# A change to a kernel

A Trainium2 kernel in raw Bass. Each change is traced through the code before it is run; then its result is given, and at the end why.

## The inputs

From the reference program:

~~~python
D_MODEL = 1024
BATCH = 1
SEQ = 256
DEPTH = 2
N_A_LAYERS = (DEPTH + 1) // 2
N_B_LAYERS = DEPTH // 2
DIFF_HEAD_DIM = 64
DIFF_V_DIM = 2 * DIFF_HEAD_DIM
DIFF_HEADS = D_MODEL // DIFF_V_DIM
MOBA_HEAD_DIM = 64
MOBA_HEADS = D_MODEL // MOBA_HEAD_DIM
MOBA_BLOCK = 256
MOBA_TOPK = 3
D_FF = 4 * D_MODEL
REL_BUCKETS = 32
REL_MAX_DIST = 128
REL_HEADS = 2 * DIFF_HEADS
Q_BLOCK = 128
DEEPNORM_ALPHA = (2 * DEPTH) ** 0.25
DEEPNORM_BETA = (8 * DEPTH) ** -0.25
LN_EPS = 1e-5
DEPTH_2 = 1
RET_HEADS = 4
RET_DK = 256
RET_DV = 256
RET_CHUNK = 128
MLA_HEADS = 8
MLA_NOPE = 128
MLA_ROPE = 64
MLA_V = 128
MLA_Q_LORA = 384
MLA_KV_LORA = 256
ATTN_BLOCK = 128
ROPE_THETA = 10000.0
N_GROUPS = 4
EXPERTS_PER_GROUP = 8
TOP_K = 2
D_EXPERT = 256
EPS = 1e-6
RET_QK_W = RET_HEADS * RET_DK
RET_V_W = RET_HEADS * RET_DV
MLA_V_W = MLA_HEADS * MLA_V
SPLITS = [RET_QK_W, RET_QK_W, RET_V_W, RET_V_W, MLA_Q_LORA, MLA_KV_LORA, MLA_ROPE, D_MODEL, D_MODEL]
IN_W = sum(SPLITS)
def setup_inputs(seed=0):
    out = dict(first_inputs(seed))
    for name, value in second_inputs(seed + 1).items():
        if name != "x":
            out[name + "_2"] = value
    return out
def setup_inputs(seed=0):
    import zlib
    import numpy as np
    out = dict(_drawn_inputs(seed))
    spreads = {}
    factors = {'lam_a': 8.0,
     'subln_a': 7.066,
     'b_ada_2': 2.784,
     'norm1_2': 6.261,
     'norm2_2': 4.839,
     'q_norm_2': 8.0,
     'kv_norm_2': 8.0,
     'b_grp_2': 6.046,
     'b_exp_2': 5.93,
     'final_norm_2': 2.834}
    for name, (base, spread) in spreads.items():
        noise = np.random.default_rng([zlib.crc32(name.encode()), seed]).standard_normal(out[name].shape)
        drawn = base * np.exp(spread * noise) if base else spread * noise
        out[name] = __import__('jax').numpy.asarray(drawn.astype(out[name].dtype))
    for name, factor in factors.items():
        out[name] = (out[name] * factor).astype(out[name].dtype)
    return out
~~~

## The kernel

This version passes the check below. Parts that the changes do not touch are left out, as marked.

~~~python
import math
from contextlib import ExitStack
import numpy as np
import concourse.bass as bass
from concourse import mybir
D = 1024
KT = D // 128
SEQ = 256
QT = SEQ // 128
D_FF = 4096
PAIRS = D_FF // 256
RING = 4
# ... lines 13 to 18 left out
EXPERTS = 32
SLOTS = 32
ROUNDS = SEQ // SLOTS
QUADS = EXPERTS // 4
CHUNKS = ROUNDS * QUADS
# ... lines 24 to 26 left out
EPS = 1e-6
# ... lines 28 to 80 left out
def program(nc, A):
# ... lines 82 to 84 left out
    with ctx:
        def sb(name, shape, dt=f32):
            return ctx.enter_context(nc.sbuf_tensor(name, shape, dt))
# ... lines 88 to 98 left out
        h_tm = sb("h_tm", [128, QT, D])
# ... lines 100 to 107 left out
        q_t = sb("q_t", [128, KT, SEQ])
# ... lines 109 to 111 left out
        mod = sb("mod", [128, 6144])
        stage = sb("stage", [128, 2, 1024])
        rows = sb("rows", [128, 2, 1024])
        rows_g, rows_b = rows[:, 0, :], rows[:, 1, :]
        pe_rope = rows[:, :, :].rearrange("p a b -> p (a b)")[:, 0:1536].rearrange("p (a t) -> p a t", a=6)
        late_mask = rows[:, 1, 512:896]
        with nc.sbuf_tensor("chunk_tabs", [128, 8 + 72], i32) as chunk_tabs:
            tabs = chunk_tabs
# ... lines 120 to 128 left out
        st6 = sb("st6", [128, 8, 2, 6])
        mv = sb("mv", [128, 8, 2])
        sv = sb("sv", [128, 8])
        sr = sb("sr", [128, 8])
        rstd = sb("rstd", [128, 8])
# ... lines 134 to 149 left out
        bias = big[:, 0:4096].rearrange("p (h k) -> p h k", h=16)
# ... lines 151 to 168 left out
        def carve(part, *dims):
            size = math.prod(dims)
# ... lines 171 to 180 left out
        hid_e = carve(0, 256)
        silu_e = carve(0, 256)
        turned = carve(0, 512)
        y_hi, y_lo = (x_lo[:, 4 * i:4 * i + 4, :].rearrange("p (a b) t -> p a (b t)", a=2) for i in range(2))
        place_t = hid_hi[:, 0, 0, :]
        w3_first = [stage[:, :, :].rearrange("p a b -> p (a b)"), mod[:, 0:2048], big[:, 0:2048], big[:, 2048:4096]]
        w2_slots = [big[:, 4096:6144], v_tm[:, :, :].rearrange("p a b -> p (a b)"), mod[:, 2048:4096],
                    o_tm[:, :, :].rearrange("p a b -> p (a b)")]
        upto = carve(1, QUADS, QUADS)
        steps_of = carve(1, QUADS, ROUNDS)
# ... lines 191 to 194 left out
        passed = mod[:, 4096:4672].rearrange("p (i s) -> p i s", s=QUADS)
        w3_other = [(q_t[:, :, :].rearrange("p a b -> p (a b)"),), (h_tm[:, :, :].rearrange("p a b -> p (a b)"),),
                   (rows[:, :, :].rearrange("p a b -> p (a b)"),), (mod[:, 4096:5120], w3_half[:, :])]
# ... lines 198 to 204 left out
        gates, picked, posn = (carve(1, QT, EXPERTS) for _ in range(3))
        w_rt = carve(1, KT, 36)
        now = sb("now", [128, 8])
        gate_now = sb("gate_now", [128, 8])
# ... lines 209 to 214 stand in the diff
            return [(slice(4 * half, 4 * half + 4), slice(q * 128, (q + 1) * 128)) for half in range(2)
                    for q in range(QT)]
        def halves_of_tiles():
            return [(slice(4 * half, 4 * half + 4), slice(q * 128, (q + 1) * 128)) for q in range(QT)
# ... lines 219 to 221 left out
        def head_banks(c):
            return pp[:, :, :] if c >= 6 else acc[:, 2 * (c % 2):2 * (c % 2) + 2, :]
        def head_bank(c, m):
            return head_banks(c)[:, m, :]
        acc = ctx.enter_context(nc.psum_tensor("acc", [128, 4, 512], f32))
        pp = ctx.enter_context(nc.psum_tensor("pp", [128, 2, 512], f32))
        tp = ctx.enter_context(nc.psum_tensor("tp", [128, 2, 512], f32))
        ret_bank = [acc[:, i, :] for i in (0, 2, 1, 3)]
        up_bank, turn_bank, y_bank = pp[:, 0, :], pp[:, 1, :], (tp[:, 0, :], tp[:, 1, :])
        def sem(name):
            return ctx.enter_context(nc.semaphore(name))
# ... lines 233 to 236 left out
        S = {n: sem(n) for n in """
            w_used half_used hi_ready lo_ready xf_ready x_split xh_ready part_ready tile_ready sq_done late_in mask_in consts_in x_in relb_in vec_in lam_in onehot_in rowsg_in rowsb_in small_in badd_in
            relb_set vecrow_set bias_mm bias_copied bias_dram bias_in vec_mm vec_done
            tp_ready tp_done tp_split v_done q_done k_done sc_ready nmax_ready exp_done attw_ready o_ready o_done
            oms_done osq_ready osq_rstd o_scaled ln_stat ln_rstd ln_out h_done relu_done hid_ready
            dve_chain pool_chain lam_ready lam_exp c_silu ada_step ada_done mod_mm mod_done modc_done
            lat_copied lat_stat lat_rstd lat_done rq_done rk_done uqr_in ukv_in ukv_used kpe_done uq_ready uq_done vmla_done
# ... lines 244 to 251 stand in the diff
            return w[kt * 128:(kt + 2) * 128, cols].rearrange("(k p) n -> p k n", p=128)
        def w_cols(w, cols):
            return w[:, cols].rearrange("(k p) n -> p k n", p=128)
        def raw_half(b, k):
# ... lines 256 to 278 left out
        def _(sp):
            def load(b, src, at=0):
                n = src.shape[1] * src.shape[2]
                if b >= RING:
                    old = b - RING
                    if is_split(old):
                        sp.wait_ge(S["lo_ready"], half_index(old, 1) + 1)
                    else:
                        sp.wait_ge(S["w_used"], whole_index(old) + 1)
                dst = ring[:, slot_of(b), 0:n].rearrange("p (k n) -> p k n", k=src.shape[1])
                sp.dma_start(dst, src).then_inc(w_full[slot_of(b)], 16)
            def cols(a, n):
                return slice(a, a + n)
            sp.dma_start(consts[:, :], A["consts"]).then_inc(S["consts_in"], 16)
            sp.dma_start(h_tm[:, :, :], A["x"][0, :, :].rearrange("(q p) n -> p q n", p=128)).then_inc(S["x_in"], 16)
            for layer in range(2):
# ... lines 295 to 314 left out
                for j in range(PAIRS):
# ... lines 316 to 318 left out
                    if layer == 1 and j == 4:
                        for x in range(2):
                            sp.dma_start(ukv[x], A["w_ukv_2"][0, 128 * x:128 * x + 128, :]).then_inc(S["ukv_in"], 16)
# ... lines 322 to 339 left out
            w2 = A["w2_2"][0, :, :, :, :].rearrange("g e (p k) n -> (g e) p k n", p=128)
            def load_part(dst, src, done):
                sp.dma_start(dst.rearrange("p (k n) -> p k n", k=src.shape[1]), src).then_inc(done, 16)
# ... lines 343 to 351 left out
            for b, w, c in ((B_RV, w_in, 2048), (B_RG, w_in, 3072), (B_GR, w_in, 4800), (B_GM, w_in, 5824),
                            (B_RO, A["w_ret_o_2"][0, :, :], 0), (B_MO, A["w_mla_o_2"][0, :, :], 0)):
                for i in range(4):
                    half, k = divmod(i, 2)
                    load(b + i, w[512 * k:512 * k + 512, cols(c + 512 * half, 512)].rearrange("(k p) n -> p k n", p=128))
                    if b + i == B_GR + 1:
                        sp.wait_ge(S["st_ready"], 4)
                        load_w3(0, 0)
                    elif b + i == B_RO + 2:
                        sp.wait_ge(S["yret_ready"], QT)
                        load_w3(0, 2)
                    elif b + i == B_MO + 1:
                        sp.wait_ge(S["xh_ready"], 20)
                        load_w3(0, 1)
            for i in range(4):
                load(B_WO + i, w_row_tiles(A["w_out_2"][0, :, :], 2 * i, cols(0, D)))
                if i == 1:
                    sp.wait_ge(S["ret_merged"], 2 * QT)
                    load_w3(0, 3)
            sp.wait_ge(S["mla_merged"], 2 * QT)
            load_w2(0, 0)
            for i in range(4):
                sp.wait_ge(S["lo_ready"], half_index(B_WO + i, 1) + 1)
                load_w1(0, slot_of(B_WO + i))
            sp.wait_ge(S["half_used"], half_index(B_WO + 3, 1) + 1)
# ... lines 377 to 379 left out
            sp.wait_ge(S["u_done"], QT)
            sp.wait_ge(S["lg_ready"], 1)
# ... lines 382 to 385 left out
            sp.wait_ge(S["tables_done"], 1)
            load_w3(1, 3)
            sp.wait_ge(S["res_in"], 1)
            load_w3(1, 1)
            sp.wait_ge(S["trips_ready"], 1)
            for s in range(1, QUADS):
                done = sp.value_load(tabs[0:1, s - 1:s], min_val=1, max_val=CHUNKS)
                if s + 1 < QUADS:
                    sp.wait_ge(S["w1_used"], done)
                    for e in range(4):
                        load_w1(s + 1, e)
                sp.wait_ge(S["w2_used"], done)
                if s + 1 < QUADS:
                    for e in range(4):
                        load_w2(s, e)
# ... lines 401 to 418 stand in the diff
        def _(pool):
            n = [0]
            def link(ins):
                n[0] += 1
                ins.then_inc(S["pool_chain"], 1)
# ... lines 424 to 433 left out
            pool.dma_start(lam_rows, bass.AP(A["lam_a"].tensor, 0, [[0, 128], [1, 256]])).then_inc(S["lam_in"], 16)
# ... lines 435 to 439 left out
            link(pool.memset(mod[:, :], 0.0))
            pool.dma_start(mod[0:1, :], A["b_ada_2"]).then_inc(S["badd_in"], 16)
            pool.wait_ge(S["bias_dram"], 16)
            t = A["bias_dram"].tensor
            for a in range(GROUPS):
                src = bass.AP(t, 127 + (512 - RUN) * a, [[512 - 1, RUN], [COPIES * 512, 16], [1, 256]])
                pool.dma_start(bias[RUN * a:RUN * a + RUN, :, :], src).then_inc(S["bias_in"], 16)
# ... lines 447 to 481 left out
            pool.memset(turned, 0.0).then_inc(S["turned_done"], 1)
            pool.wait_ge(S["turned_done"], 1)
# ... lines 484 to 486 left out
            pool.tensor_copy(y_lo[:, 0, :], turned).then_inc(S["y0_low"], 1)
            pool.tensor_copy(y_lo[:, 1, :], turned).then_inc(S["y1_low"], 1)
        @block.tensor
        def _(pe):
# ... lines 491 to 669 left out
            def attention(layer):
# ... lines 671 to 711 left out
                def heads(g, count):
                    if layer == 0:
                        pe.wait_ge(S["o_scaled"], count)
# ... lines 715 to 1075 left out
            def gather(half):
                for j in range(4):
                    f = slice(512 * half + 128 * j, 512 * half + 128 * j + 128)
                    for q in range(QT):
                        last = pe.matmul(y_bank[half][:, 128 * j:128 * j + 128], u_tm[:, q, f], sel[:, q, :],
                                         start=(q == 0), stop=(q == 1))
                last.then_inc(S["xe_ready"], 1)
            busy(1, tp[:, 0, :])
            pe.wait_ge(S["u_done"], QT)
            pe.wait_ge(S["sel_ready"], 1)
            gather(0)
# ... lines 1087 to 1098 stand in the diff
                        last = pe.matmul(up_bank[32 * e:32 * e + 32, 256 * part:256 * part + 256],
                                         xe[:, kt, 32 * e:32 * e + 32], weight(e, slice(256 * kt, 256 * kt + 256)),
                                         start=(kt == 0), stop=(kt == KT - 1))
                return last
            def turn_chunk(i):
                pe.wait_ge(S["gsel_ready"], i + 1)
                pe.wait_ge(S["hid_done"], i + 1)
                for f in range(2):
                    pe.transpose(turn_bank[:, 128 * f:128 * f + 128], hid_e[:, 128 * f:128 * f + 128], ident)
                for q in range(QT):
                    last = pe.transpose(turn_bank[:, 256 + 128 * q:384 + 128 * q], gsel[:, q, :], ident)
                last.then_inc(S["turn_ready"], 1)
            def down_part(half, f):
                for e in range(4):
                    last = pe.matmul(y_bank[half][32 * e:32 * e + 32, :],
                                     turned[:, 128 * f + 32 * e:128 * f + 32 * e + 32],
                                     w2_slots[e][:, 1024 * f + 512 * half:1024 * f + 512 * half + 512],
# ... lines 1116 to 1122 left out
            chunks = 0
            for s in range(QUADS):
                begun, chunks = chunks, pe.value_load(tabs[0:1, s:s + 1], min_val=s + 1, max_val=CHUNKS)
                pe.wait_ge(w1_in[s % 2], 64 * (s // 2 + 1))
                with pe.Fori(begun, chunks) as i:
                    pe.wait_ge(S["xe_done"], i * 2 + 2)
                    up(0, lambda e, cols: w1_slots[:, 4 * (s % 2) + e, cols]).then_inc(S["w1_used"], 1)
                    pe.wait_ge(w3_in[s % 2], (80 if s % 2 else 64) * (s // 2 + 1))
                    up(1, lambda e, cols: third(s, e, cols)).then_inc(S["w3_used"], 1)
                    pe.wait_ge(S["sel_ready"], i + 2)
                    pe.wait_ge(S["y0_low"], i + 1)
                    gather(0)
                    combine(0)
                    pe.wait_ge(S["y1_low"], i + 1)
                    combine(1)
                    turn_chunk(i)
                    gather(1)
                    pe.wait_ge(S["w2_full"], 64 * s + 64)
                    pe.wait_ge(S["turned_done"], i + 2)
                    if s + 1 < QUADS:
                        pe.wait_ge(S["xe_done"], i * 2 + 3)
                        for f in range(2):
                            last = down_part(0, f)
                        last.then_inc(S["y0_ready"], 1)
                        pe.wait_ge(S["xe_done"], i * 2 + 4)
                        for f in range(2):
                            last = down_part(1, f)
                        last.then_inc(S["w2_used"], 1)
                    else:
                        pe.wait_ge(S["xe_done"], i * 2 + 4)
                        for half in range(2):
# ... lines 1154 to 1165 stand in the diff
            def copied(dsts, scales=None, shifts=None):
                g = groups[0]
                groups[0] += 1
                act.wait_ge(S["tp_ready"], g + 1)
                off = 0
                for i, dst in enumerate(dsts):
# ... lines 1172 to 1175 left out
                    if scales is None:
                        last = act.activation(dst, src, ACT.Copy)
                    elif shifts is None:
                        last = act.activation(dst, src, ACT.Identity, scale=scales[i])
                    else:
                        last = act.activation(dst, src, ACT.Identity, scale=scales[i], bias=shifts[i])
                    off += n
                last.then_inc(S["tp_done"], 1)
            def to_feature_major(dst, scale=None, shift=None, fast=True):
                for q in range(QT):
                    for half in range(2):
                        fs = range(4 * half, 4 * half + 4)
                        if scale is None:
                            copied([dst[:, 4 * half:4 * half + 4, q * 128:(q + 1) * 128]])
                        else:
                            copied([dst[:, f, q * 128:(q + 1) * 128] for f in fs], [scale(f) for f in fs],
                                   None if shift is None else [shift(f) for f in fs])
# ... lines 1193 to 1218 left out
            def high_part(b, k):
# ... lines 1220 to 1225 left out
                act.activation(shaped(high_half(b, k), raw), raw, ACT.Copy).then_inc(S["hi_ready"], 1)
# ... lines 1227 to 1240 left out
            act.activation(bias_rows, pp[0:16, 0, :], ACT.Copy).then_inc(S["bias_copied"], 1)
            high(B_ATT[0] + 1)
            def exps(n, b):
                act.wait_ge(S["nmax_ready"], n + 1)
                for m in range(2):
                    for q in range(QT):
                        cols = slice(0, 128) if q == 0 else slice(128, 384)
                        last = act.activation(prob[:, b, m, cols], prob[:, b, m, cols], ACT.Exp,
                                              bias=nmax[:, b, 2 * q + m:2 * q + m + 1],
                                              accum_out=esum[:, b, 2 * q + m:2 * q + m + 1])
                last.then_inc(S["exp_done"], 1)
            def attention(layer):
                b = B_ATT[layer]
                high(b + 2, n=2)
                if layer == 0:
                    act.wait_ge(S["vec_mm"], 1)
                    act.activation(vec[:, :], pp[:, 1, 0:128], ACT.Copy).then_inc(S["vec_done"], 1)
# ... lines 1258 to 1281 left out
                def squares(c):
                    if layer == 0:
                        act.wait_ge(S["o_done"], c + 1)
                        for q in range(QT):
                            last = act.activation(lam_rows[:, 128 * q:128 * q + 128],
                                                  o_tm[:, q, 128 * c:128 * c + 128], ACT.Square,
                                                  accum_out=head_ms[:, q, c:c + 1])
# ... lines 1289 to 1292 left out
                def heads_root(first, last, count):
                    if layer == 0:
                        act.wait_ge(S["osq_ready"], count)
                        act.activation(head_rstd[:, :, first:last], head_ms[:, :, first:last], ACT.Sqrt)\
                            .then_inc(S["osq_rstd"], 1)
                scale = lam_s[:, 1:2] if layer == 0 else None
# ... lines 1299 to 1338 left out
            def norm_root(i, q):
                act.wait_ge(S["ln_stat"], QT * i + q + 1)
                act.activation(rstd[:, q:q + 1], sr[:, q:q + 1], ACT.Sqrt).then_inc(S["ln_rstd"], 1)
# ... lines 1342 to 1369 left out
            def half_out(half, dst, function, done):
                for q in range(QT):
                    act.activation(dst[:, q, 512 * half:512 * half + 512], acc[:, 2 * q + half, :], function)\
                        .then_inc(done, 1)
# ... lines 1374 to 1376 left out
            def mod_rows(part):
                for half in range(2):
                    at = 2048 + 1024 * part + 512 * half
                    act.wait_ge(S["mod_mm"], 2 * part + half + 2)
                    act.activation(mod[:, at:at + 512], pp[:, half, :], ACT.Copy).then_inc(S["mod_done"], 1)
# ... lines 1382 to 1388 left out
            def mixer_root(q):
                act.wait_ge(S["r_stat"], q + 1)
                act.activation(rstd[:, 2 + q:3 + q], sr[:, 2 + q:3 + q], ACT.Sqrt).then_inc(S["r_rstd"], 1)
# ... lines 1392 to 1399 left out
            act.wait_ge(S["r_rstd"], 1)
            act.activation(o_tm[:, 0, :], h_tm[:, 0, :], ACT.Identity, scale=rstd[:, 2:3]).then_inc(S["r_row0"], 1)
# ... lines 1402 to 1418 left out
            act.activation(rstd[:, 0:4], sr[:, 0:4], ACT.Sqrt).then_inc(S["lat_rstd"], 1)
# ... lines 1420 to 1426 left out
            for pair in range(4):
                act.wait_ge(S["uq_ready"], pair + 1)
                act.activation(qn_t[:, 2 * pair:2 * pair + 2, :].rearrange("p a b -> p (a b)"), pp[:, pair % 2, :],
                               ACT.Copy).then_inc(S["uq_done"], 1)
            act.wait_ge(S["uq_done"], 6)
            for pair in range(4):
                act.wait_ge(S["uq_ready"], 6 + pair + 1)
                act.activation(kn_t[:, 2 * pair:2 * pair + 2, :].rearrange("p a b -> p (a b)"), pp[:, pair % 2, :],
                               ACT.Copy).then_inc(S["uq_done"], 1)
# ... lines 1436 to 1462 left out
            for h in range(4):
                act.wait_ge(S["y_ready"], h + 1)
                act.activation(o_tm[:, :, 256 * h:256 * h + 256], ret_bank[h].rearrange("p (a b) -> p a b", a=2),
                               ACT.Copy).then_inc(S["y_done"], 1)
            act.wait_ge(S["hn_stat"], 1)
            act.activation(rstd[:, :], sr[:, :], ACT.Sqrt).then_inc(S["hn_rstd"], 1)
# ... lines 1469 to 1509 left out
            def router_root(q):
                act.wait_ge(S["r_stat"], 2 + q + 1)
                act.activation(rstd[:, q:q + 1], sr[:, q:q + 1], ACT.Sqrt).then_inc(S["r_rstd"], 1)
            def router_turned(q):
                for half in range(2):
                    copied([q_t[:, 4 * half:4 * half + 4, q * 128:(q + 1) * 128]])
            act.activation(warm[:, :], rstd[:, 0:1], ACT.Sqrt)
# ... lines 1517 to 1520 left out
            act.activation(modc[:, 0, :], acc[:, 0, 0:8], ACT.Copy).then_inc(S["cols_done"], 1)
# ... lines 1522 to 1525 left out
            act.activation(brow[0:1, 0:36], acc[0:1, 1, 0:36], ACT.Copy).then_inc(S["crow_done"], 1)
            act.wait_ge(S["crow_mm"], 2)
            act.activation(lg_shift, pp[:, 0, 64:100], ACT.Copy).then_inc(S["crow_done"], 1)
            act.wait_ge(S["lg_max"], 1)
            for q in range(QT):
                last = act.activation(group_exp[:, q, :], lg_groups[:, q, :], ACT.Exp, bias=group_top[:, q:q + 1],
                                      accum_out=group_sum[:, q:q + 1])
# ... lines 1533 to 1535 left out
            def take_gathered(half):
                act.activation(xe[:, 4 * half:4 * half + 4, 0:128], y_bank[half].rearrange("p (a b) -> p a b", a=4),
                               ACT.Copy).then_inc(S["xe_done"], 1)
            for half in range(2):
                act.wait_ge(S["xe_ready"], half + 1)
# ... lines 1541 to 1555 stand in the diff
                act.activation(y_hi[:, 0, :].rearrange("p (a b) -> p a b", a=4), y_f[0], ACT.Copy)\
                    .then_inc(S["y0_done"], 1)
# ... lines 1558 to 1567 stand in the diff
            def link(ins):
                n[0] += 1
                ins.then_inc(S["dve_chain"], 1)
                dve.wait_ge(S["dve_chain"], n[0])
            def column(name, i=0):
# ... lines 1573 to 1579 left out
            def split_plain(scale=None, parts=None, count=4, out=x_pair, order=halves_of_tiles()):
                at = plain[0] % 4
                for place in (order[at:at + count] if parts is None else map(quarter, parts)):
# ... lines 1583 to 1587 left out
                    if scale is None:
                        last = dve.tensor_tensor(lo, src, hi, ALU.subtract)
                    else:
                        last = dve.scalar_tensor_tensor(lo, src, scale, hi, ALU.mult, ALU.subtract)
# ... lines 1592 to 1650 left out
            def attention(layer):
# ... lines 1652 to 1661 left out
                def second(c):
                    b = c % 2
                    dve.wait_ge(S["exp_done"], 8 * layer + c + 1)
                    if layer == 1:
                        dve.reciprocal(rsum[:, b, :], esum[:, b, :]).then_inc(S["attw_ready"], 1)
# ... lines 1667 to 1696 left out
                if layer == 0:
# ... lines 1698 to 1700 left out
                    dve.tensor_reduce(lam_s[:, 0:2], lam_t[:, :, :], AX.X, ALU.add).then_inc(S["lam_ready"], 1)
# ... lines 1702 to 1709 left out
                def heads_stat(first, last):
                    if layer == 0:
# ... lines 1712 to 1714 left out
                        dve.reciprocal(ms, ms).then_inc(S["osq_ready"], 1)
                def heads_scale(first, last, count):
                    if layer == 0:
                        dve.wait_ge(S["osq_rstd"], count)
                        for q in range(QT):
                            o3 = o_tm[:, q, 128 * first:128 * last].rearrange("p (h d) -> p h d", d=128)
                            r = head_rstd[:, q, first:last].unsqueeze(2).to_broadcast([128, last - first, 128])
                            ins = dve.tensor_tensor(o3, o3, r, ALU.mult)
                        ins.then_inc(S["o_scaled"], 1)
                scale = lam_s[:, 1:2] if layer == 0 else None
# ... lines 1725 to 1762 left out
            def gain_rows(count):
                dve.wait_ge(S["rowsg_in"], 16 * count)
                dve.wait_ge(S["rowsb_in"], 16 * count)
# ... lines 1766 to 1771 left out
                dve.wait_ge(S["h_done"], count)
            def row_stats(q, src, eps, done, rms=False):
# ... lines 1774 to 1783 left out
                dve.reciprocal(sr[:, q:q + 1], sv[:, q:q + 1]).then_inc(done, 1)
# ... lines 1785 to 1796 left out
            def tile_stat(q):
                link(dve.bn_aggr(mv[:, q, :], st6[:, q, :, :].rearrange("p a b -> p (a b)")))
                link(dve.tensor_scalar(sv[:, q:q + 1], mv[:, q, 1:2], LN_EPS, None, ALU.add))
                dve.reciprocal(sr[:, q:q + 1], sv[:, q:q + 1]).then_inc(S["ln_stat"], 1)
# ... lines 1801 to 1859 left out
            def last_norm(q):
# ... lines 1861 to 1863 left out
                dve.scalar_tensor_tensor(h_tm[:, q, :], o_tm[:, q, :], rstd[:, q:q + 1], rows_b,
                                         ALU.mult, ALU.add).then_inc(S["rows_ready"], 1)
# ... lines 1866 to 1871 left out
            def mixer_stat(q):
# ... lines 1873 to 1875 left out
                dve.reciprocal(sr[:, 2 + q:3 + q], sv[:, at]).then_inc(S["r_stat"], 1)
# ... lines 1877 to 1890 left out
            dve.wait_ge(S["r_rstd"], 2)
            dve.tensor_scalar(o_tm[:, 1, :], h_tm[:, 1, :], rstd[:, 3:4], None, ALU.mult).then_inc(S["r_out"], 1)
            split_input(3)
            low(B_C + 1, n=5)
            def rotate(out1, out2, bank, cos, sin, done, count, tmp):
# ... lines 1896 to 1901 left out
                dve.tensor_tensor(out2, a[:, 1, :], b[:, 0, :], ALU.add).then_inc(done, 1)
                dve.wait_ge(done, count)
# ... lines 1904 to 1917 left out
            dve.reciprocal(sr[:, 0:4], sv[:, 0:4]).then_inc(S["lat_stat"], 1)
# ... lines 1919 to 1940 left out
            def second(c):
                dve.wait_ge(S["exp_done"], 16 + c + 1)
                dve.reciprocal(rsum[:, c % 2, :], esum[:, c % 2, :]).then_inc(S["attw_ready"], 1)
# ... lines 1944 to 1998 left out
            dve.reciprocal(sr[:, :], sv[:, :]).then_inc(S["hn_stat"], 1)
# ... lines 2000 to 2055 left out
            def residual(q):
                bank = acc[:, 2 * q:2 * q + 2, :].rearrange("p a b -> p (a b)")
                link(dve.tensor_tensor(o_tm[:, q, :], bank, mod[:, 2048:3072], ALU.mult))
                dve.tensor_tensor(h_tm[:, q, :], h_tm[:, q, :], o_tm[:, q, :], ALU.add).then_inc(S["res_ready"], 1)
# ... lines 2060 to 2064 left out
            def scale(q):
                dve.wait_ge(S["res_ready"], q + 1)
                dve.tensor_tensor(o_tm[:, q, :], h_tm[:, q, :], mod[:, 4096:5120], ALU.mult).then_inc(S["m_ready"], 1)
            def shift(q):
                by_row, by_tile = "p (j k) -> p j k", "p (k j) -> p j k"
                dve.wait_ge(S["m_ready"], q + 1)
                dve.wait_ge(S["r_rstd"], 2 + q + 1)
                dve.scalar_tensor_tensor(u_tm[:, q, :].rearrange(by_tile, k=KT), o_tm[:, q, :].rearrange(by_row, k=KT),
                                         rstd[:, q:q + 1], mod[:, 3072:4096].rearrange(by_row, k=KT),
                                         ALU.mult, ALU.add).then_inc(S["u_done"], 1)
            def router_stat(q):
# ... lines 2076 to 2078 left out
                dve.reciprocal(sr[:, q:q + 1], sv[:, at]).then_inc(S["r_stat"], 1)
# ... lines 2080 to 2137 left out
            def select():
                dve.tensor_tensor(by_slot(sel), iota[:, 1:SLOTS + 1].unsqueeze(1).to_broadcast([128, 8, SLOTS]),
                                  now[:, :].unsqueeze(2).to_broadcast([128, 8, SLOTS]), ALU.is_equal)\
                    .then_inc(S["sel_ready"], 1)
# ... lines 2142 to 2148 left out
            link(dve.scalar_tensor_tensor(steps_of, most.unsqueeze(2).to_broadcast([128, QUADS, ROUNDS]), 1.0,
                                          limits.unsqueeze(1).to_broadcast([128, QUADS, ROUNDS]), ALU.max, ALU.is_gt))
            link(dve.tensor_reduce(counts, steps_of, AX.X, ALU.add))
            link(dve.tensor_tensor(steps_of, upto, counts.unsqueeze(1).to_broadcast([128, QUADS, QUADS]), ALU.mult))
            ends, quad_f = tabs_f[:, 0:8], tabs_f[:, 8:80]
            link(dve.tensor_reduce(ends, steps_of, AX.X, ALU.add))
            every_end = ends.unsqueeze(1).to_broadcast([128, 72, QUADS])
            link(dve.tensor_tensor(passed, iota.unsqueeze(2).to_broadcast([128, 72, QUADS]), every_end, ALU.is_ge))
            link(dve.tensor_reduce(quad_f, passed, AX.X, ALU.add))
            link(dve.tensor_scalar(quad_f, quad_f, float(QUADS - 1), None, ALU.min))
            dve.tensor_copy(tabs[:, :], tabs_f).then_inc(S["trips_ready"], 1)
            link(dve.tensor_tensor(passed, passed, every_end, ALU.mult))
            link(dve.tensor_reduce(base_f, passed, AX.X, ALU.max))
            dve.tensor_tensor(shift_f, iota, base_f, ALU.subtract).then_inc(S["tables_done"], 1)
            dve.wait_ge(S["tables_done"], 1)
# ... lines 2164 to 2166 left out
            dve.reciprocal(group_sum, group_sum)
            link(dve.tensor_scalar(first_gate, ratio, 1.0, None, ALU.add))
            dve.tensor_tensor(group_one, group_one, of_tiles(group_sum), ALU.mult)
            link(dve.reciprocal(first_gate, first_gate))
            link(dve.tensor_tensor(first_gate, first_gate, chosen, ALU.mult))
            link(dve.tensor_tensor(second_gate, first_gate, ratio, ALU.mult))
            dve.tensor_tensor(first_at, first_at, of_groups(first_gate), ALU.mult)
            link(dve.tensor_tensor(second_at, second_at, of_groups(second_gate), ALU.mult))
            link(dve.tensor_tensor(gates.rearrange(of_expert, e=8), first_at, second_at, ALU.add))
            link(dve.tensor_copy(of_tile(gate_now), gates[:, :, 0:4]))
# ... lines 2177 to 2188 stand in the diff
                    .then_inc(S["dve_chain"], 1)
# ... lines 2190 to 2238 stand in the diff
    t = {"ident": np.eye(128, dtype=f)}
    pos = np.arange(SEQ, dtype=f)
    def rope(dim, copies):
        inv = (f(10000.0) ** (-np.arange(0, dim, 2, dtype=f) / f(dim))).astype(f)
        angle = pos[None, :] * inv[:, None]
# ... lines 2244 to 2285 left out
~~~

## The check

Each version is built for the chip and then run in the instruction-level simulator with its race detector on. The run must end, and the outputs must be finite and agree with the reference within bounds. A version can fail by a data race, a semaphore race, a deadlock, NaN or inf, wrong values, a read of memory that it has not written, or a refusal by the build. The simulator fills memory that was never written with NaN and refuses most reads of bytes that still belong to an earlier tile. The race detector takes semaphore waits and drains, with what follows from them, as order. Queue order serves between TensorE's matmuls and transposes, except in the row-tile case below; on another engine it does not order a compute instruction's write after an earlier compute instruction's read, whatever the distance. It also counts as data races, when nothing orders them, two engines on one PSUM bank and 32-partition quadrant, reads included; two matmuls from different row tiles of one tiling mode into one bank and quadrant; and two Pool instructions in which different Q7 cores both read or both write the same 16 partitions, the cores being counted from each operand's start partition. A wait on an engine's compute instruction covers its earlier compute instructions. Most reads of SBUF or PSUM bytes last written under another tensor's name are refused, padding included.

## Change 1, to the kernel above

~~~diff
--- before.py
+++ after.py
@@ -209,6 +209,8 @@
         slot_gate = sb("slot_gate", [128, 1])
         warm = sb("warm", [128, 1])
         squares = scr[:, 0, 0:1024]
+        places = turned[:, 256:512]
+        squares_f = q_t[:, :, :].rearrange("p (n a) b -> p n (a b)", a=2)
         y_f = [k_t[:, 4 * half:4 * half + 4, 128:256] for half in range(2)]
         x_pair = x_hi, x_lo
         def tiles_of_halves():
@@ -244,8 +246,8 @@
             rv_done sret_ready st_ready y_ready y_done hn_stat hn_rstd rg_done gr_done yret_ready ret_merged gm_done
             mla_taken mla_merged out_stored out_ready
             r_stat r_rstd rows_ready r_row0 r_out res_ready m_ready sq2_done u_done cols_mm cols_done crow_mm crow_done lg_ready lg_max lg_exp lg_m2 lg_e2 mask_ready pos_ready trips_ready
-            sel_ready gsel_ready xe_ready xe_done w1_used res_in tables_done w3_used w2_used w2_full w2_rest gain_in silu_done hid_done turn_ready turned_done y0_ready y0_scaled y1_scaled y0_done y1_done y0_low y1_low
-            sums_ready final_chain
+            sel_ready gsel_ready xe_ready xe_done w1_used res_in tables_done w3_used w2_used w2_full w2_rest w2_last gain_in silu_done hid_done turn_ready turned_done y0_ready y0_scaled y1_scaled y0_done y1_done y0_low y1_low
+            sums_ready squared root_ready places_set gained out_scaled
             """.split()}
         block = ctx.enter_context(nc.Block())
         def w_row_tiles(w, kt, cols):
@@ -401,18 +403,18 @@
                     sp.wait_ge(S["w3_used"], done)
                     for e in range(4):
                         load_w3(s + 1, e)
-            for f in range(2):
+            for f, at, size, done in ((0, 0, 1024, "w2_full"), (1, 0, 512, "w2_rest"), (1, 512, 512, "w2_last")):
                 for e in range(4):
-                    load_part(w2_slots[e][:, 1024 * f:1024 * f + 1024], w2[4 * QUADS - 4 + e, :, f:f + 1, :],
-                              S["w2_rest" if f else "w2_full"])
+                    load_part(w2_slots[e][:, 1024 * f + at:1024 * f + at + size],
+                              w2[4 * QUADS - 4 + e, :, f:f + 1, at:at + size], S[done])
             done = sp.value_load(tabs[0:1, QUADS - 1:QUADS], min_val=QUADS, max_val=CHUNKS)
             sp.wait_ge(S["w3_used"], done)
             sp.dma_start(rows_b, bass.AP(A["final_norm_2"].tensor, 0, [[0, 128], [1, 1024]]))\
                 .then_inc(S["gain_in"], 16)
-            for i in range(2 * QT):
-                q, half = divmod(i, 2)
+            for q, half, done, count in ((0, 1, "out_ready", 1), (0, 0, "out_ready", 2), (1, 0, "out_scaled", 1),
+                                         (1, 1, "out_ready", 3)):
                 cols = slice(512 * half, 512 * half + 512)
-                sp.wait_ge(S["out_ready"], i + 1)
+                sp.wait_ge(S[done], count)
                 sp.dma_start(A["out"][0, q * 128:(q + 1) * 128, cols], h_tm[:, q, cols]).then_inc(S["out_stored"], 16)
             sp.wait_ge(S["out_stored"], 32 * QT)
         @block.gpsimd
@@ -1087,12 +1089,11 @@
             gather(1)
             residual_in(1).then_inc(S["res_in"], 1)
             pe.wait_ge(S["trips_ready"], 1)
-            def combine(half, stop=False, tiles=range(QT)):
-                for q in tiles:
+            def combine(half):
+                for q in range(QT):
                     for y in (y_hi, y_lo):
-                        last = pe.matmul(acc[:, 2 * q + half, :], place_t[:, 128 * q:128 * q + 128], y[:, half, :],
-                                         start=False, stop=stop and y is y_lo)
-                return last
+                        pe.matmul(acc[:, 2 * q + half, :], place_t[:, 128 * q:128 * q + 128], y[:, half, :],
+                                  start=False, stop=False)
             def up(part, weight):
                 for kt in range(KT):
                     for e in range(4):
@@ -1154,12 +1155,14 @@
                             down_part(half, 0)
                         pe.wait_ge(S["w2_rest"], 64)
                         down_part(0, 1).then_inc(S["y0_ready"], 1)
+                        pe.wait_ge(S["w2_last"], 64)
                         down_part(1, 1).then_inc(S["w2_used"], 1)
-            pe.wait_ge(S["y0_low"], chunks + 1)
-            combine(0, stop=True).then_inc(S["sums_ready"], 1)
-            pe.wait_ge(S["y1_low"], chunks + 1)
-            for q in range(QT):
-                combine(1, stop=True, tiles=[q]).then_inc(S["sums_ready"], 1)
+            pe.wait_ge(S["places_set"], 1)
+            for half in range(2):
+                pe.wait_ge(S["y0_scaled" if half == 0 else "y1_scaled"], chunks)
+                for q in range(QT):
+                    pe.matmul(acc[:, 2 * q + half, :], places[:, 128 * q:128 * q + 128], y_f[half],
+                              start=False, stop=True).then_inc(S["sums_ready"], 1)
         @block.scalar
         def _(act):
             groups = [0]
@@ -1541,15 +1544,19 @@
                 take_gathered(half)
             act.wait_ge(S["trips_ready"], 1)
             chunks = act.value_load(tabs[0:1, 7:8], min_val=QUADS, max_val=CHUNKS)
-            with act.Fori(0, chunks) as i:
-                act.wait_ge(S["w3_used"], i + 1)
+            def silu_of(done):
+                act.wait_ge(S["w3_used"], done)
                 act.activation(silu_e, up_bank[:, 0:256], ACT.Silu).then_inc(S["silu_done"], 1)
-                act.wait_ge(S["xe_ready"], i * 2 + 3)
-                take_gathered(0)
-                act.wait_ge(S["turn_ready"], i + 1)
+            def turned_of(done):
+                act.wait_ge(S["turn_ready"], done)
                 act.activation(turned[:, 0:256], turn_bank[:, 0:256], ACT.Copy)
                 act.activation(turned[:, 256:512], turn_bank[:, 256:512], ACT.Copy,
                                accum_out=slot_gate[:, 0:1]).then_inc(S["turned_done"], 1)
+            with act.Fori(0, chunks - 1) as i:
+                silu_of(i + 1)
+                act.wait_ge(S["xe_ready"], i * 2 + 3)
+                take_gathered(0)
+                turned_of(i + 1)
                 act.wait_ge(S["xe_ready"], i * 2 + 4)
                 take_gathered(1)
                 act.wait_ge(S["y0_scaled"], i + 1)
@@ -1558,10 +1565,31 @@
                 act.wait_ge(S["y1_scaled"], i + 1)
                 act.activation(y_hi[:, 1, :].rearrange("p (a b) -> p a b", a=4), y_f[1], ACT.Copy)\
                     .then_inc(S["y1_done"], 1)
-            act.activation(warm[:, :], slot_gate[:, :], ACT.Sqrt)
-            for q in range(QT):
-                act.wait_ge(S["r_stat"], 4 + q + 1)
-                act.activation(rstd[:, q:q + 1], sr[:, q:q + 1], ACT.Sqrt).then_inc(S["r_rstd"], 1)
+            silu_of(chunks)
+            act.wait_ge(S["xe_ready"], chunks * 2 + 1)
+            take_gathered(0)
+            turned_of(chunks)
+            act.wait_ge(S["xe_ready"], chunks * 2 + 2)
+            take_gathered(1)
+            act.activation(warm[:, :], rstd[:, 0:1], ACT.Sqrt)
+            def final_squares(half, q):
+                act.wait_ge(S["sums_ready"], 2 * half + q + 1)
+                act.activation(squares_f[:, 2 * half + q, :], acc[:, 2 * q + half, :], ACT.Square, accum_out=sv[:, 2 * half + q:2 * half + q + 1])\
+                    .then_inc(S["squared"], 1)
+            def final_root(q):
+                act.wait_ge(S["squared"], 3 + q)
+                act.wait_ge(S["r_stat"], 5)
+                act.activation(rstd[:, q:q + 1], sv[:, 2 + q:3 + q], ACT.Sqrt, scale=1.0 / D, bias=sv[:, 4 + q:5 + q])\
+                    .then_inc(S["root_ready"], 1)
+            final_squares(0, 0)
+            final_squares(0, 1)
+            final_squares(1, 0)
+            final_root(0)
+            final_squares(1, 1)
+            final_root(1)
+            act.wait_ge(S["r_stat"], 7)
+            act.wait_ge(S["gained"], 1)
+            act.activation(h_tm[:, 1, 0:512], h_tm[:, 1, 0:512], ACT.Copy, scale=sr[:, 1:2]).then_inc(S["out_scaled"], 1)
         @block.vector
         def _(dve):
             n = [0]
@@ -2177,12 +2205,25 @@
             dve.wait_ge(S["trips_ready"], 1)
             chunks = dve.value_load(tabs[0:1, 7:8], min_val=QUADS, max_val=CHUNKS)
             base = n[0]
-            with dve.Fori(0, chunks) as i:
-                quad = dve.value_load(tabs[0:1, bass.ds(i + 9, 1)], min_val=0, max_val=QUADS - 1)
-                dve.wait_ge(S["sel_ready"], i + 1)
+            by_half, by_part = "p (j k) -> p j k", "p (k j) -> p j k"
+            def gates_of(done):
+                dve.wait_ge(S["sel_ready"], done)
                 dve.tensor_tensor(by_slot(gsel), by_slot(sel), gate_now[:, :].unsqueeze(2).to_broadcast([128, 8, SLOTS]),
                                   ALU.mult).then_inc(S["gsel_ready"], 1)
-                dve.wait_ge(S["gsel_ready"], i + 1)
+                dve.wait_ge(S["gsel_ready"], done)
+            def hidden_of(done):
+                dve.wait_ge(S["silu_done"], done)
+                dve.tensor_tensor(hid_e.rearrange(by_part, k=2), silu_e.rearrange(by_half, k=2),
+                                  up_bank[:, 256:512].rearrange(by_half, k=2), ALU.mult).then_inc(S["hid_done"], 1)
+            def scaled_of(half, done):
+                dve.wait_ge(S["y0_ready" if half == 0 else "w2_used"], done)
+                last_row = mod[:, 5120 + 512 * half:5632 + 512 * half].rearrange("p (a b) -> p a b", a=4)
+                dve.scalar_tensor_tensor(y_f[half], y_bank[half].rearrange("p (a b) -> p a b", a=4),
+                                         slot_gate[:, 0:1], last_row, ALU.mult, ALU.mult)\
+                    .then_inc(S[f"y{half}_scaled"], 1)
+            with dve.Fori(0, chunks - 1) as i:
+                quad = dve.value_load(tabs[0:1, bass.ds(i + 9, 1)], min_val=0, max_val=QUADS - 1)
+                gates_of(i + 1)
                 dve.tensor_copy(of_tile(gate_now), gates[:, :, bass.ds(quad * 4, 4)])
                 dve.tensor_tensor(of_tile(now), posn[:, :, bass.ds(quad * 4, 4)],
                                   shift_f[:, bass.ds(i + 1, 1)].unsqueeze(2).to_broadcast([128, QT, 4]), ALU.subtract)\
@@ -2190,49 +2231,38 @@
                 dve.wait_ge(S["dve_chain"], i + (base + 1))
                 dve.wait_ge(S["xe_ready"], i * 2 + 2)
                 select()
-                dve.wait_ge(S["silu_done"], i + 1)
-                by_row, by_part = "p (j k) -> p j k", "p (k j) -> p j k"
-                dve.tensor_tensor(hid_e.rearrange(by_part, k=2), silu_e.rearrange(by_row, k=2),
-                                  up_bank[:, 256:512].rearrange(by_row, k=2), ALU.mult).then_inc(S["hid_done"], 1)
+                hidden_of(i + 1)
                 dve.wait_ge(S["turned_done"], i + 2)
                 dve.tensor_scalar(place_t, turned[:, 256:512], 0.0, None, ALU.is_gt)
                 for half in range(2):
-                    dve.wait_ge(S["y0_ready" if half == 0 else "w2_used"], i + 1)
-                    last_row = mod[:, 5120 + 512 * half:5632 + 512 * half].rearrange("p (a b) -> p a b", a=4)
-                    dve.scalar_tensor_tensor(y_f[half], y_bank[half].rearrange("p (a b) -> p a b", a=4),
-                                             slot_gate[:, 0:1], last_row, ALU.mult, ALU.mult)\
-                        .then_inc(S[f"y{half}_scaled"], 1)
+                    scaled_of(half, i + 1)
                     dve.wait_ge(S[f"y{half}_done"], i + 1)
                     dve.tensor_tensor(y_lo[:, half, :].rearrange("p (a b) -> p a b", a=4), y_f[half],
                                       y_hi[:, half, :].rearrange("p (a b) -> p a b", a=4), ALU.subtract)\
                         .then_inc(S[f"y{half}_low"], 1)
+            gates_of(chunks)
+            dve.wait_ge(S["xe_ready"], chunks * 2)
+            select()
+            hidden_of(chunks)
+            dve.wait_ge(S["turned_done"], chunks + 1)
+            dve.tensor_scalar(places, places, 0.0, None, ALU.is_gt).then_inc(S["places_set"], 1)
+            scaled_of(0, chunks)
+            scaled_of(1, chunks)
             dve.wait_ge(S["gain_in"], 16)
-            fin = [0]
-            def flink(ins):
-                fin[0] += 1
-                ins.then_inc(S["final_chain"], 1)
-                dve.wait_ge(S["final_chain"], fin[0])
-            def final_half(q, half):
-                dve.wait_ge(S["sums_ready"], 1 if half == 0 else 2 + q)
-                return dve.bn_stats(st6[:, q, half, :], acc[:, 2 * q + half, :])
-            def final_stats(q):
-                flink(final_half(q, 1))
-                flink(dve.bn_aggr(mv[:, q, :], st6[:, q, :, :].rearrange("p a b -> p (a b)")))
-                flink(dve.scalar_tensor_tensor(sv[:, q:q + 1], mv[:, q, 0:1], mv[:, q, 0:1], mv[:, q, 1:2],
-                                               ALU.mult, ALU.add))
-                flink(dve.tensor_scalar(sv[:, q:q + 1], sv[:, q:q + 1], EPS, None, ALU.add))
-                dve.reciprocal(sr[:, q:q + 1], sv[:, q:q + 1]).then_inc(S["r_stat"], 1)
+            for q in range(QT):
+                dve.wait_ge(S["squared"], q + 1)
+                last = dve.tensor_tensor(h_tm[:, q, 0:512], acc[:, 2 * q, :], rows_b[:, 0:512], ALU.mult)
+            last.then_inc(S["gained"], 1)
+            dve.tensor_scalar(sv[:, 4:6], sv[:, 0:2], 1.0 / D, EPS, ALU.mult, ALU.add).then_inc(S["r_stat"], 1)
             def final_rows(q):
-                dve.wait_ge(S["r_rstd"], 4 + q + 1)
-                for half in range(2):
-                    cols = slice(512 * half, 512 * half + 512)
-                    dve.scalar_tensor_tensor(h_tm[:, q, cols], acc[:, 2 * q + half, :], rstd[:, q:q + 1],
-                                             rows_b[:, cols], ALU.mult, ALU.mult).then_inc(S["out_ready"], 1)
-            final_half(0, 0)
-            final_half(1, 0)
-            final_stats(0)
-            final_stats(1)
+                dve.wait_ge(S["root_ready"], q + 1)
+                dve.reciprocal(sr[:, q:q + 1], rstd[:, q:q + 1]).then_inc(S["r_stat"], 1)
+                dve.wait_ge(S["r_stat"], 6 + q)
+                dve.scalar_tensor_tensor(h_tm[:, q, 512:1024], acc[:, 2 * q + 1, :], sr[:, q:q + 1],
+                                         rows_b[:, 512:1024], ALU.mult, ALU.mult).then_inc(S["out_ready"], 1)
             final_rows(0)
+            dve.wait_ge(S["gained"], 1)
+            dve.tensor_scalar(h_tm[:, 0, 0:512], h_tm[:, 0, 0:512], sr[:, 0:1], None, ALU.mult)                .then_inc(S["out_ready"], 1)
             final_rows(1)
 def constant_tables():
     f = np.float32
~~~

### Trace

1. Inventory, in diff order.
   - Names `places` (`turned[:, 256:512]`) and `squares_f` (`q_t` as [128, 4, 512]).
   - Semaphores: `w2_last`, `squared`, `root_ready`, `places_set`, `gained`, `out_scaled` come, `final_chain` goes.
   - SP: the last quad's second w2 part is loaded in two column halves; output stores are reordered.
   - PE: `combine` loses `stop` and its return; `w2_last` wait; the tail multiplies `places` by `y_f` into `acc`.
   - ACT: the loop runs `chunks - 1` trips, the last chunk is peeled, squares, roots and one output scaling are added.
   - DVE: the loop is peeled likewise; `places`, gain product, sums and output rows are new.

2. w2 loads. For f=1, `at` 0 goes to slot columns 1024:1536 with `w2_rest`, `at` 512 to 1536:2048 with `w2_last`, four DMAs each, so 64 each. `down_part(0, 1)` reads 1024:1536 after `w2_rest` 64; `down_part(1, 1)` reads 1536:2048 after `w2_last` 64. f=0 still brings `w2_full` to 64*8 = 512, which PE awaits at s=7. The Trainium skill's DMA page says that only the full count means landed; both waits are for the full count.

3. DVE peeled chunk. Initial `sel_ready` is 1. Trip i=0 waits 1 and its `select()` gives 2. With chunks=8 the loop has trips 0 to 6; trip 3 waits `sel_ready` 4 and gives 5; trip 6 leaves 8. `gates_of(8)` is met. Is the tail `select()` still needed? PE at i=7 waits `sel_ready` 9, and the tail supplies it after `xe_ready` 16, equal to i*2+2. It repeats the old selection, whose gather is discarded. `gsel_ready` was awaited, so the read of `sel` precedes its rewrite; `now` was closed by `dve_chain`, one increment per remaining trip.

4. ACT peeled chunk. `silu_of(8)` matches `w3_used` 8. `xe_ready` waits are 17 and 18, the former i*2+3 and i*2+4 at i=7. `xe_done` reaches 2+16 = 18, which PE awaits as i*2+4. `turned_done` becomes 9, awaited by PE (i+2) and DVE (chunks+1). PE's `turn_chunk` needs `gsel_ready` 8 and `hid_done` 8, both supplied by the DVE tail. No cycle appears: DVE needs `y0_ready` only after `places_set`.

5. Low parts. PE at i=7 waits `y0_low` 8 and `y1_low` 8. Pool gives 1 and seven trips give 7, total 8. These combines use chunk 6's y. Chunk 7 is added by the tail, once. `y0_scaled` and `y1_scaled` count 7+1 = 8, equal to the tail wait.

6. Does the DVE tail overwrite `y_f` while it is still being read? ACT's read is covered by `y0_done`/`y1_done` in trip 6. DVE's own subtract increments `y0_low` or `y1_low`, PE awaits them, and DVE awaits the later `y0_ready` or `w2_used`. So the write-after-read is ordered by a chain and not merely by queue order.

7. `places` in place. ACT writes `turned[:, 256:512]` before `turned_done` 9; PE's `down_part` reads only columns 0:256. DVE's trip-6 read into `place_t` precedes `y0_low` 8, which PE waits for before turning, so ACT's overwrite is ordered too. The bytes carry the name of the tensor behind `turned` throughout.

8. Tail matmul operands. `places` [128, 128] is already the form of a fp32 stationary operand used in `down_part`; `y_f[half]` is [128, 4, 128], 512 columns at stride 256 per group, into one 512-column bank. Is a three-dimensional moving operand against a flat output accepted? The element count agrees and the access pattern is legal for TensorE; the builder's shape test is not printed. The declaration of `k_t` is left out, but `y_f` was taken as the full-precision value. `start=False` adds to the open sums, since earlier combines left the bits set.

9. PSUM banks. PE's tail writes banks 0, 2, 1, 3 with `sums_ready` 1 to 4. ACT squares read bank 0 after 1, bank 2 after 2, bank 1 after 3, bank 3 after 4. DVE reads bank 0 after `squared` 1, bank 2 after 2, bank 1 after `root_ready` 1 and bank 3 after `root_ready` 2. `final_root(0)` comes after the bank 1 square and `final_root(1)` after the bank 3 square, so ACT and DVE never share a bank.

10. The statistics. Squares land in `sv` 0, 1, 2, 3 for (half, q) = (0,0), (0,1), (1,0), (1,1). DVE writes `sv[:, 4:6]` = `sv[:, 0:2]`/D + EPS after `squared` 2 and raises `r_stat` from 4 (two mixer, two router) to 5. `final_root(q)` takes sqrt(`sv[2+q]`/D + `sv[4+q]`), the whole-row RMS, after `squared` 3+q and `r_stat` 5. The reciprocals give 6 and 7; DVE waits 6+q and ACT waits 7. All new increments of `r_stat` are DVE's, in order.

11. The `warm` activation reads `rstd[:, 0:1]`, later written by `final_root(0)` on the same engine. Is that write unordered? `final_root(0)` waits `squared` 3, raised by later ACT instructions, and that wait covers the earlier read. It closes.

12. Reused memory. `q_t`, `h_tm` and `rows` are w3 slots of odd quads, the last being s=7. `squares_f` is written after `sums_ready`, later than every PE read; `h_tm` is written after `squared`; `rows_b` is loaded after `w3_used` reaches its end and is awaited through `gain_in` 16. PE awaited the w3 DMAs, so those writes are ordered as well.

13. Outputs. DVE writes gained halves for q=0 and 1, `gained` becoming 1. Row 0: high half `out_ready` 1, low half after `gained` is 2; row 1 high half is 3. ACT scales row 1's low half after `gained` 1 and `r_stat` 7, giving `out_scaled` 1. SP's four tuples match these counts, and 4*16 = 64 = 32*QT. Does `ACT.Copy` take a per-partition scale? Printed earlier uses pair such a scale with `Identity`; the ScalarE pages of the Trainium skill allow pointer scale and bias whatever the table, so nothing printed forbids it.

14. Arithmetic: acc times gain times 1/rms in every quadrant of the output. Five net semaphores are added; the full total cannot be formed. No definite fault emerges. The riskiest accesses are the tail matmul on strided `y_f`, ordered by `pe.wait_ge(S["y0_scaled" if half == 0 else "y1_scaled"], chunks)`, and the in-place `Copy` with `scale=sr[:, 1:2]`, closed by `act.wait_ge(S["r_stat"], 7)`. The forecast is a pass, with a small remainder for a builder refusal.

Verdict before the run: it passes the check (chance of passing: 80 in 100).

### Result

The version passed the check. It also gave the right result on a Trainium2 chip.

## Why change 1 passed

A near version failed with a data race:

~~~text
RaceCondition: Single-core race (core 0)
READ(slot_gate) without proper synchronization with prior op WRITE(slot_gate) which is Activation instruction #708, but this READ is only synchronized with Activation instructions through #705.
Prior Instruction I-9260 : ACT Activation out=[dt.float32@scr_set+1280:[[3072, 128], [1, 256]], dt.float32@slot_gate_set:[[1, 128], [1, 1]]] in=[dt.float32@pp_set+768:[[1024, 128], [1, 256]], 0, 1, 0] func=ActivationFunctionType.Copy  update:S[turned_done]++1
Current Instruction I-9265 : ACT Activation out=[dt.float32@warm_set:[[1, 128], [1, 1]]] in=[dt.float32@slot_gate_set:[[1, 128], [1, 1]], 0, 1, 0] func=ActivationFunctionType.Sqrt 
~~~

From that version to this one (the hunks that bear on the fault; 5 others are left out):

~~~diff
--- before.py
+++ after.py
@@ -1572,8 +1572,8 @@
             act.wait_ge(S["xe_ready"], chunks * 2 + 2)
             take_gathered(1)
-            act.activation(warm[:, :], slot_gate[:, :], ACT.Sqrt)
+            act.activation(warm[:, :], rstd[:, 0:1], ACT.Sqrt)
             def final_squares(half, q):
                 act.wait_ge(S["sums_ready"], 2 * half + q + 1)
-                act.activation(squares_f, acc[:, 2 * q + half, :], ACT.Square, accum_out=sv[:, 2 * half + q:2 * half + q + 1])\
+                act.activation(squares_f[:, 2 * half + q, :], acc[:, 2 * q + half, :], ACT.Square, accum_out=sv[:, 2 * half + q:2 * half + q + 1])\
                     .then_inc(S["squared"], 1)
             def final_root(q):
~~~

The easiest place to break was the `Sqrt` warm-up after the peeled last chunk. `turned_of(chunks)` writes `slot_gate` through `accum_out`. ACT then waits only for `xe_ready` at `chunks * 2 + 2`. PE raises that in `gather(1)`, before its own wait on `turned_done`, so it proves nothing about the `slot_gate` write.

The near version read `slot_gate[:, :]` there. Its message names exactly that pair: the Copy #708 updating `turned_done`, and the Sqrt into `warm`, synchronized only through #705. The rule, from the message, is that ACT queue order does not order this read after the write.

This version reads `rstd[:, 0:1]`. Its last earlier writer is `router_root(0)`. DVE's `shift` waits for `r_rstd` before raising `u_done`, PE waits for `u_done` before gathering, and ACT waits for `xe_ready`. The later overwrite in `final_root(0)` waits for `squared` 3.

In the kernel before the change the `slot_gate` read was safe: each trip waited for `y0_scaled`, which DVE raised after waiting for `turned_done`. Peeling removed that wait from the last chunk.

The near version also wrote one `squares_f` area four times; four separate slices remove that overlap. Whether it would have been reported is not run.

The trace in hindsight. Step 11 came nearest to the deciding place, but tested only the later overwrite of `rstd`. It did not trace the earlier write by `router_root(0)`, nor note that `y0_scaled` no longer guards the last chunk. One detail of step 8 is false: `places` is 256 columns wide, the tail takes 128 of them per matmul, and the stationary slices in `down_part` have 32 columns, not 128; the verdict does not rest on it. Step 14 ranked the tail matmul and the in-place `Copy` as the riskiest accesses; the near run points to the warm-up read. Step 8 rested on the left-out declaration of `k_t` and an unseen shape test, and step 13 doubted `Copy` with a pointer scale; the build and the chip run settle both, as they settle the open semaphore total in step 14.

To carry over. When the last trip is peeled off a loop and waits are dropped from it, check each following ACT read of a value that ACT wrote late in that trip, an accumulator output above all: find a wait that covers the writer, not just queue order.
